# A change to a kernel

A Trainium2 kernel in raw Bass. Each change is traced through the code before it is run; then its result is given, and at the end why.

## The inputs

From the reference program:

~~~python
D_MODEL = 1024
BATCH = 1
SEQ = 256
DEPTH = 1
GLA_HEADS = 4
GLA_DK = 64
GLA_DV = 128
GLA_RANK = 16
GLA_TAU = 16.0
GLA_CHUNK = 64
MOBA_HEADS = 8
MOBA_HD = 64
MOBA_BLOCK = 256
MOBA_TOPK = 3
MOBA_QCHUNK = 64
ROPE_THETA = 10000.0
MIX_WIDTH = GLA_HEADS * GLA_DV + MOBA_HEADS * MOBA_HD
IN_SPLITS = (GLA_HEADS * GLA_DK, GLA_HEADS * GLA_DK, GLA_HEADS * GLA_DV, GLA_HEADS * GLA_DV,
             GLA_RANK, MOBA_HEADS * MOBA_HD, MOBA_HEADS * MOBA_HD, MOBA_HEADS * MOBA_HD)
IN_WIDTH = sum(IN_SPLITS)
PEER_HEADS = 8
PEER_NKEYS = 128
PEER_N = PEER_NKEYS * PEER_NKEYS
PEER_QDIM = 256
PEER_TOPK = 16
PEER_TOKCHUNK = 128
EPS = 1e-6
DEPTH_2 = 2
PLE_DIM = 256
BLOCK = 128
SB_HEADS = 8
SB_DIM = 64
SB_WIDTH = SB_HEADS * SB_DIM
HG_HEADS = 4
HG_DK = 128
HG_DV = 128
HG_QK = HG_HEADS * HG_DK
HG_V = HG_HEADS * HG_DV
HG_CHUNK = 64
AB_SPLITS = [SB_WIDTH] * 3 + [HG_QK] * 2 + [HG_V] * 2
AB_IN = sum(AB_SPLITS)
AB_OUT = SB_WIDTH + HG_V
SW_HEADS = 16
SW_KV_HEADS = 4
def setup_inputs(seed=0):
    out = dict(first_inputs(seed))
    for name, value in second_inputs(seed + 1).items():
        if name != "x":
            out[name + "_2"] = value
    return out
def setup_inputs(seed=0):
    import zlib
    import numpy as np
    out = dict(_drawn_inputs(seed))
    spreads = {}
    factors = {'gla_b_alpha': 2.838,
     'gla_out_norm_w': 4.944,
     'moba_q_norm_w': 8.0,
     'moba_k_norm_w': 8.0,
     'mix_scale': 5.554,
     'norm2_w': 25.589,
     'mix_norm_2': 3.925,
     'hg_out_norm_2': 7.07,
     'q_norm_2': 8.0,
     'k_norm_2': 8.0,
     'sinks_2': 64.0,
     'ffn_norm_2': 3.456,
     'ffn_conv_b_2': 3.612,
     'ple_norm_2': 64.0,
     'rel_bias_2': 4.992}
    for name, (base, spread) in spreads.items():
        noise = np.random.default_rng([zlib.crc32(name.encode()), seed]).standard_normal(out[name].shape)
        drawn = base * np.exp(spread * noise) if base else spread * noise
        out[name] = __import__('jax').numpy.asarray(drawn.astype(out[name].dtype))
    for name, factor in factors.items():
        out[name] = (out[name] * factor).astype(out[name].dtype)
    return out
~~~

## The kernel

This version passes the check below. Parts that the changes do not touch are left out, as marked.

~~~python
from contextlib import ExitStack
import numpy as np
import concourse.bass as bass
from concourse import mybir
F32 = mybir.dt.float32
F32R = mybir.dt.float32r
U32 = mybir.dt.uint32
ALU = mybir.AluOpType
ACT = mybir.ActivationFunctionType
AX = mybir.AxisListType.X
P = 128
D = 1024
S = 256
TT = S // P
KC = D // P
EPS = 1e-6
NEG = -1e30
GH, GDK, GDV, GRANK, CH = 4, 64, 128, 16, 64
# ... lines 19 to 21 left out
SWH, SWKV, WIN, NBUCK = 16, 4, 128, 32
DFF = 2816
FT = DFF // P
PLE = 256
LEVELS = [1, 2, 4, 8, 16, 32]
BANK = 512
# ... lines 28 to 37 left out
SW_UNITS = 4
# ... lines 39 to 44 left out
J, N = {}, {}
_at = 0
for _name, _n in PLAN:
    J[_name], N[_name] = _at, _n
    _at += _n
END = {k: J[k] + N[k] for k in J}
# ... lines 51 to 54 left out
def shape_constants():
# ... lines 56 to 58 left out
    cols, at = [], {}
# ... lines 60 to 94 left out
def build(nc, a, out, at):
    ctx = ExitStack()
    with ctx:
        sems = {}
        def sem(name):
            if name not in sems:
                sems[name] = ctx.enter_context(nc.semaphore(name))
            return sems[name]
        def sb(name, shape, dt=F32):
            return ctx.enter_context(nc.sbuf_tensor(name, shape, dt))
        SLOT, HALF = 4096, 2048
        O_RAW, O_HI, O_LO, O_SCR, O_XN, O_X, O_T, O_PROJ, O_A, O_B, O_END = np.cumsum(
# ... lines 107 to 109 left out
        def place(name, shape, col, dt=F32):
            return nc.alloc_sbuf_tensor_at(name, shape, dt, offset=base + 4 * col)
        RAW = place("weights_raw", [P, 2 * SLOT], O_RAW)
        WHI = place("weights_hi", [P, 2 * SLOT], O_HI, F32R)
        WLO = place("weights_lo", [P, 2 * SLOT], O_LO, F32R)
        ROWS = place("expert_rows", [P, 6 * SLOT], O_RAW)
        SCR = place("scratch", [P, 4096], O_SCR)
        XN = place("x_norm", [P, TT, D], O_XN)
        X = place("x_res", [P, TT, D], O_X)
        T = place("work_t", [P, KC * S], O_T)
        XHI = place("x_normT_hi", [P, KC, S], O_T, F32R)
        XLO = place("x_normT_lo", [P, KC, S], O_B + 2048, F32R)
        PROJ = place("proj", [P, 7168], O_PROJ)
        HHI = place("hidden_hi", [P, FT, S], O_PROJ, F32R)
        HLO = place("hidden_lo", [P, FT, S], O_SCR, F32R)
        A = place("work_a", [P, 4096], O_A)
# ... lines 126 to 129 left out
        VEC = sb("vec_cols", [P, 72])
        CONV = sb("conv_cols", [P, 2, 4 * 2 * FT])
        GAIN = sb("gain_rows", [P, 2 * GDV + 4 * HD])
        ALB = sb("alpha_bias", [P, GH * GDK])
        SINK = sb("sink_rows", [P, SWH])
        SS = sb("stats", [P, 104])
        PS = ctx.enter_context(nc.psum_tensor("ps", [P, 8, BANK], F32))
        def const(name):
            o, n = at[name]
            return C[:, o:o + n]
# ... lines 140 to 144 left out
        LB_GAIN, HG_GAIN = GAIN[:, 0:GDV], GAIN[:, GDV:2 * GDV]
        QK_GAIN = [GAIN[:, 2 * GDV + n * HD:2 * GDV + (n + 1) * HD] for n in range(4)]
        proj_in = PROJ[:, 0:6144].rearrange("p (t n) -> p t n", t=TT)
        proj_ab = PROJ[:, 0:7168].rearrange("p (t n) -> p t n", t=TT)
# ... lines 149 to 154 left out
        PT = A[:, 2048:4096].rearrange("p (b t) -> p b t", t=P)
        M0, M1, M2 = (ROWS[:, n * SLOT:(n + 1) * SLOT] for n in (1, 3, 5))
        ST = M1[:, 0:1536].rearrange("p (c h v) -> p c h v", c=3, h=4)
        KSC = M1[:, 1536:3072].rearrange("p (c n) -> p c n", c=3)
        LEV = SCR[:, 3328:4096].rearrange("p (l t) -> p l t", l=6)
        AT = M2[:, 0:1024].rearrange("p (t h n) -> p t h n", t=TT, h=4)
# ... lines 161 to 166 left out
        gG, gE, gB_, gS = (M0[:, n * 512:(n + 1) * 512] for n in range(4))
        gKST = T[:, 1024:1536].rearrange("p (t n) -> p t n", t=TT)
# ... lines 169 to 208 left out
        Z1 = A[:, 2048:3072].rearrange("p (h t) -> p h t", h=8)
        L0 = B[:, 0:2048].rearrange("p (h t) -> p h t", h=8)
        L1 = B[:, 2048:3072].rearrange("p (h t) -> p h t", h=8)
# ... lines 212 to 218 stand in the diff
        hKST = T[:, 0:1024].rearrange("p (t n) -> p t n", t=TT)
        hSF = T[:, 1024:2048].rearrange("p (t n) -> p t n", t=TT)
        CT = A[:, 0:2048].rearrange("p (q n) -> p q n", q=4)
# ... lines 222 to 224 left out
        bias_scratch = nc.dram_tensor("bias_scratch", (SWH, P * PER), F32, kind="Internal").ap()
        pe_done, evac_done = sem("pe_done"), sem("evac_done")
# ... lines 227 to 232 stand in the diff
            return m[:, c0:c0 + n].rearrange("(c p) n -> p c n", p=P)
        w_in, ab_in, c_in = a["w_in"][0], a["ab_w_in_2"][0], a["c_w_in_2"][0]
# ... lines 235 to 242 left out
        RING = 4
# ... lines 244 to 258 left out
        for name, n, (h, size), src in PIECES:
# ... lines 260 to 266 left out
            if name.startswith("down"):
                w.used = (sem("down_used"), (FP - 1) * int(name[-1]) + n + 1) if n < FP - 1 else (pe_done, END[name])
# ... lines 269 to 277 left out
        def part(t, w, c=KC):
# ... lines 279 to 294 left out
        def _(sp):
            def free(name, n):
                for b in pieces[name, n].before:
                    sp.wait_ge(hi_ready[pieces[b].h], pieces[b].count)
                    sp.wait_ge(lo_ready[pieces[b].h], pieces[b].count)
            def load(name, n):
                w = pieces[name, n]
                free(name, n)
                sp.dma_start(part(RAW, w, w.src.shape[1]), w.src).then_inc(raw_loaded[w.h], 16)
            sp.dma_start(X[:, :, :], a["x"][0].rearrange("(t p) d -> p t d", p=P)).then_inc(sem("x_loaded"), 16)
            sp.dma_start(C[:, :], a["c_small"]).then_inc(sem("const_loaded"), 16)
            rows = [("norm1_w", 8), ("mix_norm_2", 16), ("ffn_norm_2", 16), ("ple_norm_2", 16), ("mix_scale", 8)]
            r = 0
            for name, n in rows:
                sp.dma_start(VROW[r:r + n, :], a[name].rearrange("l (c p) -> (l c) p", p=P)).then_inc(sem("vec_loaded"), 16)
                r += n
            load("win", 0)
            for l in range(2):
                taps = a["ffn_conv_2"][l].rearrange("k (c p) -> (k c) p", p=P)
                sp.dma_start(CROW[2 * l][:, :], taps[0:4 * FT, :]).then_inc(sem("conv_loaded"), 16)
                sp.dma_start(CROW[2 * l + 1][0:2 * FT, :], taps[4 * FT:6 * FT, :]).then_inc(sem("conv_loaded"), 16)
                sp.dma_start(CROW[2 * l + 1][2 * FT:4 * FT, :],
                             a["ffn_conv_b_2"][l:l + 1, :].rearrange("k (c p) -> (k c) p", p=P)).then_inc(sem("conv_loaded"), 16)
            sp.dma_start(OH, a["c_onehot"]).then_inc(sem("rel_loaded"), 16)
            sp.dma_start(RB, a["rel_bias_2"]).then_inc(sem("rel_loaded"), 16)
            sp.dma_start(OUTSIDE, a["c_outside"]).then_inc(sem("rel_loaded"), 16)
            load("win", 1)
            sp.dma_start(W_GR, cols512(w_in, 1536, GRANK)).then_inc(sem("gr_loaded"), 16)
            sp.dma_start(W_ALPHA, a["gla_w_alpha"][0]).then_inc(sem("gr_loaded"), 16)
            for dst, src in ((LB_GAIN, a["gla_out_norm_w"]), (HG_GAIN, a["hg_out_norm_2"]), (QK_GAIN[0], a["moba_q_norm_w"]),
                             (QK_GAIN[1], a["moba_k_norm_w"]), (QK_GAIN[2], a["q_norm_2"]), (QK_GAIN[3], a["k_norm_2"]),
                             (ALB[:, :], a["gla_b_alpha"]), (SINK[:, :], a["sinks_2"])):
                sp.dma_start(dst, src[0].partition_broadcast(P)).then_inc(sem("gain_loaded"), 16)
            sp.dma_start(SCR[:, 3328:4096], a["c_levels"]).then_inc(sem("levels_loaded"), 16)
            for n in range(2, 4):
                load("win", n)
            sp.wait_ge(evac_done, END["relb"])
            sp.dma_start(bias_scratch.rearrange("h (t u) -> h t u", u=PER),
                         BROW[:, 0:PER].unsqueeze(1).broadcast_to([SWH, P, PER])).then_inc(sem("bias_written"), 16)
            for n in range(4, 6):
                load("win", n)
# ... lines 336 to 341 stand in the diff
            sp.wait_ge(evac_done, END["mb_O1"])
            sp.dma_start(N2W, a["norm2_w"][0].partition_broadcast(P)).then_inc(sem("n2w_loaded"), 16)
            sp.dma_start(SKN, a["peer_subkeys"][0].rearrange("h q k d -> k (h q) d")).then_inc(sem("subkeys_loaded"), 16)
            for n in range(2, 4):
                load("query", n)
            sp.wait_ge(sem("dots_done"), 4 * UNITS)
# ... lines 348 to 350 left out
            sp.wait_ge(pe_done, END["hg_L5"])
            sp.wait_ge(sem("h_bexp"), 1)
            load("about", 1)
            def ffn_loads(l):
                def load_up(h, col):
                    src = up_w[l].rearrange("(c p) (g n) -> p c g n", p=P, g=2)
                    dst = RAW[:, h * HALF:(h + 1) * HALF].rearrange("p (c g n) -> p c g n", c=KC, g=2)
                    for g in range(2):
                        sp.dma_start(dst[:, :, g, :], src[:, :, g, bass.ds(col, P)]).then_inc(raw_loaded[h], 16)
# ... lines 360 to 364 left out
                with sp.Fori(1, UP_BODIES) as i:
                    for q in range(RING):
                        w = pieces[f"up{l}", q]
                        sp.wait_ge(hi_ready[w.h], i + (w.count - 1))
                        sp.wait_ge(lo_ready[w.h], i + (w.count - 1))
# ... lines 370 to 375 left out
            def ple_loads(l):
                sp.dma_start(PIN[:, l], a["p_2"][l, 0].rearrange("(t p) n -> p t n", p=P)).then_inc(sem("p_loaded"), 16)
# ... lines 378 to 383 left out
            sp.wait_ge(sem("bias_written"), 16)
            sp.wait_ge(pe_done, END["down0"])
# ... lines 386 to 391 left out
            for t in range(TT):
                sp.wait_ge(sem("x_final"), t + 1)
                sp.dma_start(out[0, t * P:(t + 1) * P, :], X[:, t, :]).then_inc(sem("out_written"), 16)
            sp.wait_ge(sem("out_written"), 16 * TT)
        @block.gpsimd
# ... lines 397 to 403 stand in the diff
            for n in range(2):
                split("query", n)
            def unit(u, q, first=False):
                def hold(s, value):
                    pool.wait_ge(sem(s), value)
                    if not isinstance(value, int):
                        pool.sem_inc(sem("gather_holds"))
# ... lines 411 to 435 left out
            unit(0, 0, first=True)
            unit(1, 1)
            with pool.Fori(1, UNITS // 2) as i:
                unit(i * 2, 0)
                unit(i * 2 + 1, 1)
# ... lines 441 to 446 stand in the diff
            for l in range(2):
                for n in range(RING):
                    split(f"up{l}", n)
                def hidden(i, tiles):
                    for q in range(tiles):
# ... lines 452 to 459 left out
                        pool.tensor_tensor(lo, g, hi.bitcast(F32), ALU.subtract).then_inc(sem("hidden_ready"), 1)
# ... lines 461 to 471 left out
        def _(act):
# ... lines 473 to 478 left out
            def root(dst, src, n):
                root_no[0] += 1
                act.wait_ge(sem("sumsq_ready"), root_no[0])
                nc.scalar.activation(dst, src, ACT.Sqrt, bias=eps_col, scale=1.0 / n).then_inc(rstd, 1)
# ... lines 483 to 492 stand in the diff
            rstd_no = [0]
            def norm(k, between=()):
                root(SS[:, 2:4], SS[:, 0:2], D)
# ... lines 496 to 502 stand in the diff
            def split(name, n):
                split_hi(act, act.copy, name, n)
            eps_col = SS[:, 95:96]
# ... lines 506 to 516 left out
            def exp_unit(t, sink=None):
                u, cols = att_no[0], (t + 1) * P
                att_no[0] += 1
                neg_max = ATT(u)[:, 8:16]
                act.wait_ge(sem("att_max"), u + 1)
                for h in range(8):
                    w = PB[u % 2][:, h * cols:(h + 1) * cols]
                    ins = nc.scalar.activation(w, w, ACT.Exp, bias=neg_max[:, h:h + 1])
# ... lines 525 to 530 stand in the diff
            nc.scalar.activation(gB_, gB_, ACT.Exp, scale=-1.0).then_inc(sem("g_exp"), 1)
            nc.scalar.activation(gS, gS, ACT.Exp).then_inc(sem("g_exp"), 1)
            act.wait_ge(evac_done, END["gla_dec"])
# ... lines 534 to 539 stand in the diff
            split("wout", 1)
            x_hi(J["mix0"], MIX_COL[0])
            sqrt_table()
# ... lines 543 to 551 left out
            def diag(u, b, wait=True):
                act.wait_ge(sem("weights_ready"), u * 4 + (b + 1))
                if wait:
# ... lines 555 to 558 left out
            def act_unit(u, first=False, last=False):
                for b in range(4):
                    gelu(u, b)
                    if b > 0:
                        diag(u, b - 1, wait=not (first and b <= 2))
# ... lines 564 to 585 left out
            hq, hf, hg = proj_ab[:, :, 1536:2048], proj_ab[:, :, 2048:2560], proj_ab[:, :, 3072:3584]
# ... lines 587 to 590 left out
            nc.scalar.activation(hq, hq, ACT.Silu).then_inc(sem("h_silu"), 1)
            act.wait_ge(evac_done, END["ab"])
            nc.scalar.activation(hg, hg, ACT.Silu).then_inc(sem("h_silu"), 1)
# ... lines 594 to 599 left out
            nc.scalar.activation(hSF, hSF, ACT.Exp).then_inc(sem("h_sufexp"), 1)
            nc.scalar.activation(hT0, hBT, ACT.Exp).then_inc(sem("h_bexp"), 1)
# ... lines 602 to 614 left out
            def act_ffn(l, k):
# ... lines 616 to 620 left out
                def step(i, tiles, more):
                    def silu(q):
                        act.wait_ge(evac_done, i * RING + (j0 + q + 1))
                        nc.scalar.activation(CT[:, q, 0:S], CT[:, q, 0:S], ACT.Silu).then_inc(sem("silu_done"), 1)
                    for q in range(tiles):
                        act.wait_ge(pe_done, i * RING + (j0 + q + 1))
                        for g in range(2):
                            ins = nc.scalar.activation(CT2(q, g, S), PS[:, (j0 + q) % 8, g * S:(g + 1) * S], ACT.Identity,
                                                       bias=CONV[:, l, bass.ds(i * RING + (3 * 2 * FT + g * FT + q), 1)],
                                                       scale=CONV[:, l, bass.ds(i * RING + (2 * 2 * FT + g * FT + q), 1)])
                        ins.then_inc(sem("tap2_done"), 1)
                        if more is None:
                            w = pieces[f"up{l}", q]
                            act.wait_ge(raw_loaded[w.h], i * 32 + (w.landed + 32))
                            act.copy(WHI[:, w.cols], RAW[:, w.cols]).then_inc(hi_ready[w.h], 1)
                        else:
                            split(*more[q])
                        if q:
                            silu(q - 1)
                    silu(tiles - 1)
                    act.wait_ge(sem("hidden_ready"), i * RING + (FT * l + tiles))
# ... lines 642 to 653 left out
            def act_ple(l, k):
                norm(k)
                split(f"proj{l}", 0)
                act.wait_ge(evac_done, END[f"gate{l}"])
# ... lines 658 to 664 left out
            norm(5)
            split("c", 2)
            for n in range(2):
                root(SS[:, 56 + 16 * n:72 + 16 * n], SS[:, 8 + 16 * n:24 + 16 * n], HD)
# ... lines 669 to 676 stand in the diff
        @block.vector
        def _(v):
            own, counts = [0], {}
            def step(ins, s=None, wait=True):
                s = s or "dve_chain"
                counts[s] = counts.get(s, 0) + 1
                ins.then_inc(sem(s), 1)
                if wait:
                    v.wait_ge(sem(s), counts[s])
            def bank(j):
                v.wait_ge(pe_done, j + 1)
                return PS[:, j % 8, :]
            def freed(ins, j, wait=False):
                ins.then_inc(evac_done, 1)
                if wait:
                    v.wait_ge(evac_done, j + 1)
            def bc(ap, n, axis=2):
                x = ap.unsqueeze(axis)
                shape = list(x.shape)
                shape[axis] = n
                return x.broadcast_to(shape)
# ... lines 698 to 702 left out
            def transposed(j, n, dst, col=None):
                for m in range(n):
                    src = bank(j + m)[:, :].rearrange("p (c t) -> p c t", c=2)
# ... lines 706 to 710 left out
                v.wait_ge(evac_done, j + n)
            def key_pairs(j, n, dst):
                for m in range(n):
                    src = bank(j + m).rearrange("p (c t) -> p c t", c=2)
# ... lines 715 to 717 left out
                    freed(ins, j + m)
                v.wait_ge(evac_done, j + n)
            hi_no = [0]
            def x_lo(j, col=None):
                for m in range(4):
# ... lines 723 to 732 stand in the diff
            def norm(k, gain=None):
                if k == 0:
                    for t in range(TT):
                        step(nc.vector.tensor_tensor_reduce(out=XN[:, t], in0=X[:, t], in1=X[:, t], scale=1.0, scalar=0.0,
                                                            op0=ALU.mult, op1=ALU.add, accum_out=SS[:, t:t + 1]),
                             "sumsq_ready" if t == TT - 1 else None)
                else:
                    step(nc.vector.tensor_tensor(SS[:, 0:2], SS[:, 96:100:2], SS[:, 97:100:2], ALU.add), "sumsq_ready")
# ... lines 741 to 752 stand in the diff
                for m in range(n):
                    for t in range(TT):
                        freed(nc.vector.tensor_copy(dst[:, t, m * BANK:(m + 1) * BANK], bank(j + 2 * m + t)), j + 2 * m + t)
                    if m + 2 < n:
                        split_lo(v, name, m + 2)
                    if behind and m in behind:
                        v.wait_ge(evac_done, j + 2 * m + 2)
                        behind[m]()
                v.wait_ge(evac_done, j + 2 * n)
            def sum_squares(t, m):
                d, k = X[:, t, m * BANK:(m + 1) * BANK], 2 * t + m
                step(nc.vector.tensor_tensor_reduce(out=A[:, k * BANK:(k + 1) * BANK], in0=d, in1=d, scale=1.0, scalar=0.0,
                                                    op0=ALU.mult, op1=ALU.add, accum_out=SS[:, 96 + k:97 + k]), "sumsq_part",
                     wait=(k == 3))
# ... lines 767 to 781 left out
            freed(nc.vector.tensor_tensor(BROW, bank(J["relb"])[0:SWH, 0:384], OUTSIDE, ALU.add), J["relb"], wait=True)
            v.wait_ge(sem("gain_loaded"), 16 * 8)
            half = HD // 2
            def head_norms(view, n, ss, rs, gain, rope=False):
# ... lines 786 to 791 left out
                for t in range(TT):
# ... lines 793 to 802 left out
                    step(nc.vector.tensor_tensor(x1c, x1, cos, ALU.mult), wait=False)
                    step(nc.vector.tensor_tensor(x2s, x2, sin, ALU.mult), wait=False)
                    step(nc.vector.tensor_tensor(x2c, x2, cos, ALU.mult), wait=False)
                    step(nc.vector.tensor_tensor(x1s, x1, sin, ALU.mult))
                    step(nc.vector.tensor_tensor(x1, x1c, x2s, ALU.subtract), wait=False)
                    step(nc.vector.tensor_tensor(x2, x2c, x1s, ALU.add))
            def heads_of(proj, c0, n):
                return proj[:, :, c0:c0 + n * HD].rearrange("p t (h n) -> p t h n", n=HD)
            def moba_qk(n):
# ... lines 812 to 821 stand in the diff
                    step(nc.vector.tensor_tensor(SQ[:, t], OUTN[:, t], OUTN[:, t], ALU.mult), wait=(t == 1))
                step(nc.vector.tensor_reduce(SS[:, 8:16], SQ.rearrange("p t (h n) -> p (t h) n", n=GDV), AX, ALU.add), "sumsq_ready")
                step(nc.vector.tensor_tensor(OUTN, OUTN, gates, ALU.mult))
                reciprocal_root(SS[:, 16:24], SS[:, 16:24])
# ... lines 826 to 829 left out
            def logits(j, t, add, sink=None):
                u, cols = att_no[0], (t + 1) * P
# ... lines 832 to 834 left out
                for m in range(8 // per):
                    src = bank(j + m).rearrange("p (h s) -> p h s", h=per)
                    d = PB[u % 2][:, m * BANK:(m + 1) * BANK].rearrange("p (h s) -> p h s", h=per)
                    freed(nc.vector.scalar_tensor_tensor(out=d, in0=src, scalar=HD ** -0.5, in1=add(m * per, per, cols),
                                                         op0=ALU.mult, op1=ALU.add), j + m, m == 8 // per - 1)
                view = PB[u % 2][:, 0:8 * cols].rearrange("p (h s) -> p h s", h=8)
                step(nc.vector.tensor_reduce(st[:, 8:16], view, AX, ALU.max))
                if sink is not None:
# ... lines 843 to 849 stand in the diff
                v.wait_ge(sem("att_exp"), u + 1)
                view = PB[u % 2][:, 0:8 * nk * P].rearrange("p (h s) -> p h s", h=8)
                step(nc.vector.tensor_reduce(den, view, AX, ALU.add))
                if sinks is not None:
# ... lines 854 to 867 stand in the diff
                                          bc(ALB[:, :], TT, 1), ALU.add), J["alpha"], wait=True)
            step(nc.vector.scalar_tensor_tensor(out=gE, in0=gG, scalar=-1.0, in1=gG, op0=ALU.mult, op1=ALU.max), "g_abs")
# ... lines 870 to 878 left out
            freed(nc.vector.tensor_copy(gDECR, bank(J["gla_dec"])[:, 0:8]), J["gla_dec"], wait=True)
            logits(J["mb_L1"], 1, causal)
            q_, k_ = proj_in[:, :, 0:256], proj_in[:, :, 256:512]
            v.wait_ge(sem("g_exp"), 3)
# ... lines 883 to 892 stand in the diff
            for t in range(TT):
                j = J["gla_A"] + t
                freed(nc.vector.tensor_tensor(AT[:, t], bank(j).rearrange("p (h n) -> p h n", h=4), bc(cum, 4, 1), ALU.mult), j, True)
            v.wait_ge(sem("g_exp"), 4)
            gdec = DEC.rearrange("p (j c) -> p j c", j=2)
            for c in range(3):
                j = J["gla_U"] + c
                u = bank(j).rearrange("p (h n) -> p h n", h=4)
                freed(nc.vector.tensor_tensor(ST[:, c], u, bc(const("head_rows"), GDV), ALU.mult), j, True)
                for pair in range(2 if c else 0):
                    step(nc.vector.scalar_tensor_tensor(
# ... lines 904 to 912 stand in the diff
            for m in range(4):
                j = J["subk"] + m
                freed(nc.vector.tensor_copy(SKT[:, 4 * m:4 * m + 4, :], bank(j).rearrange("p (b t) -> p b t", b=4)), j)
            v.wait_ge(sem("n2w_loaded"), 16)
            norm(1, gain=N2W)
            def routed(u, q):
# ... lines 919 to 945 left out
                nc.vector.scalar_tensor_tensor(out=r_idx[:, q], in0=r_i[:, 0], scalar=float(NKEYS), in1=r_i[:, 1],
                                               op0=ALU.mult, op1=ALU.add).then_inc(sem("idx_ready"), 1)
                then(nc.vector.memset(SS[:, 6:7], 0.0))
                nc.vector.memset(SS[:, 7:8], 0.0).then_inc(sem("top_ready"), 1)
# ... lines 950 to 1008 left out
            hq, hf, hi, hg = (proj_ab[:, :, 1536 + 512 * n:2048 + 512 * n] for n in range(4))
# ... lines 1010 to 1033 left out
                step(nc.vector.tensor_tensor(l, l, bc(const("before"), 8, 1), ALU.mult), "sb_plus")
# ... lines 1035 to 1037 left out
            def relative(n):
                L, bt, e, _, _ = level(n)
                ref = bt[:, :, L - 1:L].broadcast_to([P, 4 * S // (2 * L), 2 * L])
                step(nc.vector.tensor_tensor(e, bt, ref, ALU.subtract), "h_rel")
            def operands(n):
                L, _, e, qv, kv = level(n)
# ... lines 1044 to 1062 stand in the diff
                d = A[:, m * BANK:(m + 1) * BANK]
                freed(nc.vector.tensor_tensor(d, d, bank(j), ALU.subtract), j, m == 5)
# ... lines 1065 to 1088 stand in the diff
                freed(nc.vector.tensor_copy(ST[:, c], bank(j).rearrange("p (h n) -> p h n", h=4)), j, True)
                for h in range(4 if c else 0):
# ... lines 1091 to 1099 stand in the diff
            def vec_ffn(l, k):
                norm(k)
                j0 = J[f"up{l}"]
                def conv(i, tiles, more):
                    for q in range(tiles):
                        v.wait_ge(sem("tap2_done"), i * RING + (FT * l + q + 1))
                        for tap in (1, 0):
# ... lines 1107 to 1115 left out
                            ins.then_inc(sem("tap1_done") if tap else evac_done, 1)
                        if more is None:
                            w = pieces[f"up{l}", q]
                            v.wait_ge(hi_ready[w.h], i + (w.count + 1))
                            nc.vector.tensor_tensor(WLO[:, w.cols], RAW[:, w.cols], WHI[:, w.cols].bitcast(F32),
                                                    ALU.subtract).then_inc(lo_ready[w.h], 1)
# ... lines 1122 to 1131 left out
            def vec_ple(l, k):
                norm(k)
                j = J[f"pT{l}"]
                src = bank(j).rearrange("p (c t) -> p c t", c=2)
# ... lines 1136 to 1154 left out
            def window_k():
                keys = heads_of(proj_c, 1024, SWKV)
# ... lines 1157 to 1163 left out
            first = att_no[0]
            def window_logits(u):
                def biased(h0, n, cols, base=8 * (u % 2)):
                    return BIAS[:, base + h0:base + h0 + n, 2 * P - cols:2 * P]
                logits(J[f"sw_L{u}"], u // 2, biased, sink=SINK[:, 8 * (u % 2):8 * (u % 2) + 8])
            window_logits(0)
            for u in range(SW_UNITS):
# ... lines 1171 to 1177 stand in the diff
            vec_ple(1, 7)
        @block.tensor
        def _(pe):
            def bank(j):
                if j >= 8:
                    pe.wait_ge(evac_done, j - 7)
                return PS[:, j % 8, :]
            def transposes(j, blocks):
                b = bank(j)
# ... lines 1187 to 1201 stand in the diff
                return pe.matmul(o, x[1], w[0], start=False, stop=last)
            def xs(c, rows):
                return XHI[:, c, rows], XLO[:, c, rows]
# ... lines 1205 to 1208 left out
            def dense(name, chunks, ready):
                pe.wait_ge(evac_done, ready)
# ... lines 1211 to 1219 left out
            pe.transpose(PS[:, J["vecs"], 0:64], VROW[0:64, :], ident[0:64, 0:64]).then_inc(pe_done, 1)
# ... lines 1221 to 1226 left out
            pe.matmul(PS[0:SWH, J["relb"], 0:384], RB, OH, start=True, stop=True).then_inc(pe_done, 1)
# ... lines 1228 to 1235 left out
            def updates(j, count, kcols, values):
                for c in range(3):
                    pe.wait_ge(sem("kst_ready"), 3 * count + c + 1)
# ... lines 1239 to 1243 left out
                pe.wait_ge(sem("state_ready"), count + 1)
# ... lines 1245 to 1261 left out
            def logits(j, t, pair, variant):
                cols = (t + 1) * P
# ... lines 1264 to 1271 left out
            def attended(u, jp, jo, t, values):
                nk = t + 1
                pe.wait_ge(sem("att_exp"), u + 1)
                for m in range(2 * nk):
                    transposes(jp + m, [PB[u % 2][:, (4 * m + n) * P:(4 * m + n + 1) * P] for n in range(4)])
                pe.wait_ge(evac_done, jp + 2 * nk)
                b = bank(jo)
                for h in range(8):
                    for k in range(nk):
                        ins = pe.matmul(b[:, h * HD:(h + 1) * HD], PT[:, h * nk + k, :], values(k, h),
                                        start=(k == 0), stop=(k == nk - 1))
                ins.then_inc(pe_done, 1)
# ... lines 1284 to 1290 left out
            pe.wait_ge(evac_done, END["gr"])
# ... lines 1292 to 1314 left out
            pe.wait_ge(evac_done, END["gla_T"])
# ... lines 1316 to 1320 left out
                ins.then_inc(pe_done, 1)
            updates(J["gla_U"], 0, lambda c, h: KSC[:, c, (h // 2) * P:(h // 2 + 1) * P], gla_values)
# ... lines 1323 to 1329 stand in the diff
                transposes(J["subk"] + m, [SKN[:, 4 * m + n, :] for n in range(4)])
            norm(1)
            pe.wait_ge(evac_done, END["norm1"])
# ... lines 1333 to 1341 left out
            def scores(m):
                t, h0 = m // 4, (m % 4) * 2
                pe.wait_ge(evac_done, query_job(h0 + 1) + 1)
# ... lines 1345 to 1402 left out
            pe.wait_ge(sem("h_silu"), 1)
# ... lines 1404 to 1421 left out
            for m in range(2):
                b = bank(J["sb_C"] + 4 + m)
                pe.matmul(b, incl, B[:, 2048 + m * BANK:2048 + (m + 1) * BANK], start=True, stop=True).then_inc(pe_done, 1)
# ... lines 1425 to 1448 left out
            updates(J["hg_U"], 1, lambda c, h: KSC[:, c, h * P:(h + 1) * P], hgrn_values)
            level(5)
# ... lines 1451 to 1457 stand in the diff
                pe.wait_ge(evac_done, END[f"norm{k}"])
                j0 = J[f"up{l}"]
                def up_tiles(i, tiles):
                    for q in range(tiles):
# ... lines 1462 to 1464 left out
                        pe.wait_ge(evac_done, i * RING + (j0 + q - RING + 1))
# ... lines 1466 to 1474 left out
                for n in range(FP):
                    pe.wait_ge(sem("hidden_ready"), FT * l + 2 * n + 2)
                    hi, lo = split_weights(f"down{l}", n, 2)
                    for t in range(TT):
                        if n == 0 and t == 1:
                            pe.wait_ge(evac_done, END[f"up{l}"])
                        for r in range(2):
                            c = 2 * n + r
                            rows = slice(t * P, (t + 1) * P)
                            for m in range(2):
                                cols = slice(m * BANK, (m + 1) * BANK)
# ... lines 1486 to 1491 left out
            def ple(l, k):
# ... lines 1493 to 1497 left out
                pe.wait_ge(evac_done, END[f"pT{l}"])
                for t in range(TT):
                    rows = slice(t * P, (t + 1) * P)
                    for m in range(2):
                        cols = slice(m * BANK, (m + 1) * BANK)
# ... lines 1503 to 1517 left out
            for u in range(SW_UNITS):
                if u + 1 < SW_UNITS:
                    window_logits(u + 1)
                g = u % 2
# ... lines 1522 to 1528 stand in the diff
_INS = ['x', 'norm1_w', 'w_in', 'gla_w_alpha', 'gla_b_alpha', 'gla_out_norm_w', 'moba_q_norm_w', 'moba_k_norm_w',
        'mix_scale', 'w_out', 'norm2_w', 'peer_w_query', 'peer_subkeys', 'peer_u', 'peer_v', 'p_2', 'mix_norm_2',
        'ab_w_in_2', 'hg_out_norm_2', 'ab_w_out_2', 'c_w_in_2', 'q_norm_2', 'k_norm_2', 'sinks_2',
# ... lines 1532 to 1549 left out
~~~

## The check

Each version is built for the chip and then run in the instruction-level simulator with its race detector on. The run must end, and the outputs must be finite and agree with the reference within bounds. A version can fail by a data race, a semaphore race, a deadlock, NaN or inf, wrong values, a read of memory that it has not written, or a refusal by the build. The simulator fills memory that was never written with NaN and refuses most reads of bytes that still belong to an earlier tile.

## Change 1, to the kernel above

~~~diff
--- before.py
+++ after.py
@@ -212,7 +212,7 @@
         hBT, hKT, hE0, hE1 = (M0[:, n * 1024:(n + 1) * 1024] for n in range(4))
         hQT = M1[:, 3072:4096]
         hQB = B[:, 3072:4096]
-        hTMP = M2[:, 3072:4096].rearrange("p (t h n) -> p t h n", t=TT, h=4)
+        hTMP = [x.rearrange("p (t h n) -> p t h n", t=TT, h=4) for x in (M2[:, 3072:4096], SCR[:, 0:1024])]
         hLN = SCR[:, 0:1024].rearrange("p (t n) -> p t n", t=TT)
         hT0 = SCR[:, 1024:2048]
         hKK = A[:, 3072:4096].rearrange("p (t n) -> p t n", t=TT)
@@ -227,6 +227,7 @@
         raw_loaded = [sem(f"raw_loaded{h}") for h in range(4)]
         hi_ready = [sem(f"hi_ready{h}") for h in range(4)]
         lo_ready = [sem(f"lo_ready{h}") for h in range(4)]
+        xn_ready = [sem(f"xn_ready{t}") for t in range(TT)]
         u_loaded = [sem(f"u_loaded{n}") for n in range(NU)]
         v_loaded = [sem(f"v_loaded{n}") for n in range(NV)]
         def cols512(m, c0, n=512):
@@ -336,6 +337,7 @@
             load("wout", 0)
             sp.wait_ge(pe_done, END["gla_A"])
             sp.wait_ge(sem("g_exp"), 4)
+            sp.wait_ge(sem("keys_decayed"), 1)
             load("wout", 1)
             for n in range(2):
                 load("query", n)
@@ -397,7 +399,21 @@
         def _(pool):
             def split(name, n):
                 split_lo(pool, name, n)
+            def chunk_keys(keys, decay, width, part):
+                pool.tensor_tensor(keys, part, decay, ALU.mult).then_inc(sem("keys_decayed"), 1)
+                pool.wait_ge(sem("keys_decayed"), 1 if width == 256 else 2)
+                for c in range(3):
+                    rows = const("chunk_rows")[:, c % 2:c % 2 + 1].broadcast_to([P, width])
+                    pool.tensor_tensor(KSC[:, c, 0:width], keys[:, c // 2], rows, ALU.mult).then_inc(sem("kst_ready"), 1)
+            def gated_gain(gain, gates):
+                for t in range(TT):
+                    g4 = gates[:, t].rearrange("p (h n) -> p h n", n=GDV)
+                    pool.tensor_tensor(g4, g4, gain.unsqueeze(1).broadcast_to([P, 4, GDV]), ALU.mult).then_inc(sem("gates_gained"), 1)
             split("win", 1)
+            pool.wait_ge(sem("g_exp"), 3)
+            chunk_keys(gKST, gS.rearrange("p (t n) -> p t n", t=TT), 256, proj_in[:, :, 256:512])
+            pool.wait_ge(sem("silu_gate"), 1)
+            gated_gain(LB_GAIN, proj_in[:, :, 1024:1536])
             split("wout", 0)
             pool.wait_ge(sem("mixed"), TT)
             split("wout", 1)
@@ -441,6 +457,17 @@
             pool.wait_ge(pe_done, END["peer"])
             for n in range(2):
                 split("ab", n)
+            pool.wait_ge(sem("h_sufexp"), 1)
+            chunk_keys(hKST, hSF, 512, hKK)
+            pool.wait_ge(evac_done, END["hg_T"])
+            pool.wait_ge(sem("h_bexp"), 1)
+            pool.tensor_tensor(hQB, hQT, hT0, ALU.mult).then_inc(sem("h_qb"), 1)
+            pool.wait_ge(sem("h_silu"), 2)
+            gated_gain(HG_GAIN, proj_ab[:, :, 3072:3584])
+            for n in range(len(LEVELS) - 1):
+                pool.wait_ge(sem("level_masked"), n + 1)
+                pool.tensor_tensor(AT, AT, hTMP[n % 2], ALU.add).then_inc(sem("level_added"), 1)
+                pool.wait_ge(sem("level_added"), n + 1)
             split("about", 0)
             pool.wait_ge(sem("mixed"), 2 * TT)
             split("about", 1)
@@ -483,10 +510,12 @@
             def x_hi(j, col=None):
                 for m in range(4):
                     act.wait_ge(pe_done, j + m + 1)
-                    for c in range(2):
+                    if col is None:
+                        ins = act.copy(XHI[:, 2 * m:2 * m + 2, :], PS[:, (j + m) % 8, :].rearrange("p (c t) -> p c t", c=2))
+                    for c in range(0 if col is None else 2):
                         f = 2 * m + c
                         ins = nc.scalar.activation(XHI[:, f, :], PS[:, (j + m) % 8, c * S:(c + 1) * S], ACT.Copy,
-                                                   scale=1.0 if col is None else VEC[:, col + f:col + f + 1])
+                                                   scale=VEC[:, col + f:col + f + 1])
                     ins.then_inc(sem("x_hi_ready"), 1)
             def sqrt_table():
                 nc.scalar.activation(SS[:, 94:95], eps_col, ACT.Sqrt)
@@ -496,7 +525,9 @@
                 if NORM_COL[k] is not None:
                     rstd_no[0] += 1
                     act.wait_ge(sem("rstd_ready"), rstd_no[0])
-                    nc.scalar.activation(XN[:, 1], X[:, 1], ACT.Copy, scale=SS[:, 3:4]).then_inc(sem("xn_ready"), 1)
+                    for m in range(2):
+                        cols = slice(m * BANK, (m + 1) * BANK)
+                        nc.scalar.activation(XN[:, 1, cols], X[:, 1, cols], ACT.Copy, scale=SS[:, 3:4]).then_inc(xn_ready[1], 1)
                 for piece in between:
                     split(*piece)
                 x_hi(J[f"norm{k}"], NORM_COL[k])
@@ -525,6 +556,11 @@
                 ins.then_inc(sem("att_exp"), 1)
                 if sink:
                     nc.scalar.activation(ATT(u)[:, 0:8], ATT(u)[:, 0:8], ACT.Exp).then_inc(sem("sink_exp"), 1)
+            def keys_first(j, t):
+                for m in range(2 * (t + 1)):
+                    act.wait_ge(pe_done, j + m + 1)
+                    act.wait_ge(evac_done, j + m)
+                    act.copy(PT[:, 4 * m:4 * m + 4, :], PS[:, (j + m) % 8, :].rearrange("p (b t) -> p b t", b=4)).then_inc(evac_done, 1)
             exp_unit(0)
             act.wait_ge(evac_done, END["gla_cum"])
             nc.scalar.activation(gE, gB_, ACT.Exp).then_inc(sem("g_exp"), 1)
@@ -534,6 +570,8 @@
             nc.scalar.activation(DEC, gDECR, ACT.Exp).then_inc(sem("g_exp"), 1)
             exp_unit(1)
             nc.scalar.activation(proj_in[:, :, 1024:1536], proj_in[:, :, 1024:1536], ACT.Silu).then_inc(sem("silu_gate"), 1)
+            keys_first(J["mb_P0"], 0)
+            keys_first(J["mb_P1"], 1)
             split("wout", 0)
             sqrt_table()
             root(SS[:, 16:24], SS[:, 8:16], GDV)
@@ -669,8 +707,11 @@
             root(SS[:, 48:56], SS[:, 40:48], HD)
             for n in range(2):
                 split("cout", n)
+            exp_unit(0, sink=True)
             for u in range(SW_UNITS):
-                exp_unit(u // 2, sink=True)
+                if u + 1 < SW_UNITS:
+                    exp_unit((u + 1) // 2, sink=True)
+                keys_first(J[f"sw_P{u}"], u // 2)
             x_hi(J["mix2"])
             act_ffn(1, 6)
             act_ple(1, 7)
@@ -723,10 +764,13 @@
                     src = bank(j + m)
                     hi_no[0] += 1
                     v.wait_ge(sem("x_hi_ready"), hi_no[0])
-                    for c in range(2):
+                    if col is None:
+                        ins = nc.vector.tensor_tensor(XLO[:, 2 * m:2 * m + 2, :], src.rearrange("p (c t) -> p c t", c=2),
+                                                      XHI[:, 2 * m:2 * m + 2, :].bitcast(F32), ALU.subtract)
+                    for c in range(0 if col is None else 2):
                         f = 2 * m + c
                         ins = nc.vector.scalar_tensor_tensor(out=XLO[:, f, :], in0=src[:, c * S:(c + 1) * S],
-                                                             scalar=1.0 if col is None else VEC[:, col + f:col + f + 1],
+                                                             scalar=VEC[:, col + f:col + f + 1],
                                                              in1=XHI[:, f, :].bitcast(F32), op0=ALU.mult, op1=ALU.subtract)
                     freed(ins, j + m)
                 v.wait_ge(evac_done, j + 4)
@@ -741,12 +785,14 @@
                 norm_no[0] += 1
                 v.wait_ge(sem("root_done"), norm_no[0])
                 step(nc.vector.reciprocal(SS[:, 2:4], SS[:, 2:4]), None if gain is not None else "rstd_ready")
-                if gain is None:
-                    step(nc.vector.tensor_scalar(XN[:, 0], X[:, 0], SS[:, 2:3], None, ALU.mult), "xn_ready", False)
-                else:
+                for m in range(2):
+                    cols = slice(m * BANK, (m + 1) * BANK)
+                    if gain is None:
+                        step(nc.vector.tensor_scalar(XN[:, 0, cols], X[:, 0, cols], SS[:, 2:3], None, ALU.mult), "xn_ready0", False)
+                        continue
                     for t in range(TT):
-                        step(nc.vector.scalar_tensor_tensor(out=XN[:, t], in0=X[:, t], scalar=SS[:, 2 + t:3 + t], in1=gain,
-                                                            op0=ALU.mult, op1=ALU.mult), "xn_ready", False)
+                        step(nc.vector.scalar_tensor_tensor(out=XN[:, t, cols], in0=X[:, t, cols], scalar=SS[:, 2 + t:3 + t],
+                                                            in1=gain[:, cols], op0=ALU.mult, op1=ALU.mult), f"xn_ready{t}", False)
                 x_lo(J[f"norm{k}"], NORM_COL[k])
             def evac_cols(name, n, dst, behind=None):
                 j = J[name]
@@ -812,10 +858,6 @@
                 head_norms(heads_of(proj_in, 1536 + 512 * n, 8), 8, SS[:, 8 + 16 * n:24 + 16 * n],
                            SS[:, 56 + 16 * n:72 + 16 * n], QK_GAIN[n], rope=True)
             evac_cols("win", 6, proj_in, {3: lambda: moba_qk(0), 4: lambda: moba_qk(1)})
-            def gated_gain(gain, gates):
-                for t in range(TT):
-                    g4 = gates[:, t].rearrange("p (h n) -> p h n", n=GDV)
-                    step(nc.vector.tensor_tensor(g4, g4, bc(gain, 4, 1), ALU.mult))
             def head_norm(first_job, gates, dst):
                 for t in range(TT):
                     freed(nc.vector.tensor_copy(OUTN[:, t], bank(first_job + t)), first_job + t, True)
@@ -843,7 +885,7 @@
                     step(nc.vector.tensor_tensor(st[:, 8:16], st[:, 8:16], sink, ALU.max))
                     step(nc.vector.tensor_tensor(st[:, 0:8], sink, st[:, 8:16], ALU.subtract))
                 step(nc.vector.tensor_scalar(st[:, 8:16], st[:, 8:16], -1.0, None, ALU.mult), "att_max")
-            def attended(u, jp, jo, t, dst, sinks=None):
+            def attended(u, jo, t, dst, sinks=None):
                 nk = t + 1
                 st = ATT(u)
                 den = st[:, 16:24]
@@ -854,14 +896,12 @@
                     v.wait_ge(sem("sink_exp"), sinks)
                     step(nc.vector.tensor_tensor(den, den, st[:, 0:8], ALU.add))
                 step(nc.vector.reciprocal(den, den))
-                for m in range(2 * nk):
-                    freed(nc.vector.tensor_copy(PT[:, 4 * m:4 * m + 4, :], bank(jp + m).rearrange("p (b t) -> p b t", b=4)), jp + m)
                 src = bank(jo).rearrange("p (h n) -> p h n", h=8)
                 freed(nc.vector.tensor_tensor(dst.rearrange("p (h n) -> p h n", h=8), src, bc(den, HD), ALU.mult), jo, True)
             def causal(h0, n, cols):
                 return bc(causal_add[:, 2 * P - cols:2 * P], n, 1)
             def moba_out(t):
-                attended(t, J[f"mb_P{t}"], J[f"mb_O{t}"], t, XN[:, t, 512:1024])
+                attended(t, J[f"mb_O{t}"], t, XN[:, t, 512:1024])
             freed(nc.vector.tensor_copy(GRT, bank(J["gr"])[0:GRANK, 0:S]), J["gr"], wait=True)
             g2 = gG.rearrange("p (t n) -> p t n", t=TT)
             freed(nc.vector.tensor_tensor(g2, bank(J["alpha"]).rearrange("p (t n) -> p t n", t=TT),
@@ -883,10 +923,6 @@
             e3, n3, s3 = (x.rearrange("p (t n) -> p t n", t=TT) for x in (gE, gB_, gS))
             step(nc.vector.tensor_tensor(gKN, k_, n3, ALU.mult), "g_qk")
             step(nc.vector.scalar_tensor_tensor(out=q_, in0=q_, scalar=GDK ** -0.5, in1=e3, op0=ALU.mult, op1=ALU.mult), "g_qk")
-            step(nc.vector.tensor_tensor(gKST, k_, s3, ALU.mult))
-            for c in range(3):
-                step(nc.vector.tensor_scalar(KSC[:, c, 0:256], gKST[:, c // 2], const("chunk_rows")[:, c % 2:c % 2 + 1], None,
-                                             ALU.mult), "kst_ready", wait=False)
             key_pairs(J["gla_T"], 1, gKZT)
             transposed(J["gla_T"] + 1, 1, gQT)
             moba_out(0)
@@ -904,9 +940,8 @@
                         out=ST[:, c, 2 * pair:2 * pair + 2], in0=ST[:, c - 1, 2 * pair:2 * pair + 2],
                         scalar=gdec[:, pair, c:c + 1], in1=ST[:, c, 2 * pair:2 * pair + 2],
                         op0=ALU.mult, op1=ALU.add), "state_ready" if c == 2 and pair == 1 else None)
-            v.wait_ge(sem("silu_gate"), 1)
-            gated_gain(LB_GAIN, proj_in[:, :, 1024:1536])
             moba_out(1)
+            v.wait_ge(sem("gates_gained"), TT)
             head_norm(J["gla_O"], proj_in[:, :, 1024:1536], XN[:, :, 0:512])
             x_lo(J["mix0"], MIX_COL[0])
             add_residual(J["wout"])
@@ -1044,19 +1079,23 @@
                 v.wait_ge(sem("h_relexp"), 2 * n + 2)
                 step(nc.vector.tensor_tensor(e[:, :, L:2 * L], e[:, :, L:2 * L], qv[:, :, L:2 * L], ALU.mult), "h_lev", False)
                 step(nc.vector.tensor_tensor(e[:, :, 0:L], e[:, :, 0:L], kv[:, :, 0:L], ALU.mult), "h_lev")
-            def add_level(n):
+            def mask_level(n):
+                if n >= 2:
+                    v.wait_ge(sem("level_added"), n - 1)
                 for t in range(TT):
                     j = J[f"hg_L{n}"] + t
-                    freed(nc.vector.tensor_tensor(hTMP[:, t], bank(j).rearrange("p (h n) -> p h n", h=4),
+                    freed(nc.vector.tensor_tensor(hTMP[n % 2][:, t], bank(j).rearrange("p (h n) -> p h n", h=4),
                                                   bc(LEV[:, n], 4, 1), ALU.mult), j, t == 1)
-                step(nc.vector.tensor_tensor(AT, AT, hTMP, ALU.add), "state_ready" if n == len(LEVELS) - 1 else None)
+                if n < len(LEVELS) - 1:
+                    v.sem_inc(sem("level_masked"))
+                else:
+                    v.wait_ge(sem("level_added"), n)
+                    step(nc.vector.tensor_tensor(AT, AT, hTMP[n % 2], ALU.add), "state_ready")
             for t in range(TT):
                 j = J["hg_D"] + t
                 freed(nc.vector.tensor_tensor(AT[:, t], bank(j).rearrange("p (h n) -> p h n", h=4), bc(ident, 4, 1), ALU.mult), j, True)
             relative(0)
             relative(1)
-            v.wait_ge(sem("h_sufexp"), 1)
-            step(nc.vector.tensor_tensor(hKST, hKK, hSF, ALU.mult))
             operands(0)
             for m in range(6):
                 j = J["sb_C"] + m
@@ -1065,24 +1104,20 @@
             for z in (Z0[:, :, 0:P], Z1):
                 step(nc.vector.tensor_tensor(z, z, bc(const("before_add"), 8, 1), ALU.add), "sb_arg", False)
             operands(1)
-            add_level(0)
+            mask_level(0)
             relative(2)
-            for c in range(3):
-                step(nc.vector.tensor_scalar(KSC[:, c], hKST[:, c // 2], const("chunk_rows")[:, c % 2:c % 2 + 1], None,
-                                             ALU.mult), "kst_ready", wait=False)
-            v.wait_ge(sem("h_bexp"), 1)
-            step(nc.vector.tensor_tensor(hQB, hQT, hT0, ALU.mult), "h_qb")
             operands(2)
-            add_level(1)
+            mask_level(1)
             relative(3)
             for t in range(TT):
                 j = J["sb_O"] + t
                 freed(nc.vector.tensor_copy(XN[:, t, 0:512], bank(j)), j)
             for n in (3, 4, 5):
                 operands(n)
-                add_level(n - 1)
+                mask_level(n - 1)
                 if n < 5:
                     relative(n + 1)
+            v.wait_ge(sem("h_bexp"), 1)
             hdec = hT0.rearrange("p (h c i) -> p h c i", h=4, c=4)
             for c in range(3):
                 j = J["hg_U"] + c
@@ -1091,9 +1126,8 @@
                     step(nc.vector.scalar_tensor_tensor(out=ST[:, c, h], in0=ST[:, c - 1, h],
                                                         scalar=hdec[:, h, c, CH - 1:CH], in1=ST[:, c, h],
                                                         op0=ALU.mult, op1=ALU.add), wait=(h == 3))
-            add_level(5)
-            v.wait_ge(sem("h_silu"), 2)
-            gated_gain(HG_GAIN, hg)
+            mask_level(5)
+            v.wait_ge(sem("gates_gained"), 2 * TT)
             head_norm(J["hg_O"], hg, XN[:, :, 512:1024])
             x_lo(J["mix1"])
             add_residual(J["about"])
@@ -1171,7 +1205,7 @@
                 if u + 1 < SW_UNITS:
                     window_logits(u + 1)
                 t, g = u // 2, u % 2
-                attended(first + u, J[f"sw_P{u}"], J[f"sw_O{u}"], t, XN[:, t, g * 512:(g + 1) * 512], sinks=u + 1)
+                attended(first + u, J[f"sw_O{u}"], t, XN[:, t, g * 512:(g + 1) * 512], sinks=u + 1)
             x_lo(J["mix2"])
             add_residual(J["cout"])
             vec_ffn(1, 6)
@@ -1187,15 +1221,17 @@
                 for n, src in enumerate(blocks):
                     ins = pe.transpose(b[:, n * P:(n + 1) * P], src, ident)
                 ins.then_inc(pe_done, 1)
-            def norm_T(j, src=None):
-                s = src if src is not None else XN
+            def mixed_T(j):
                 for m in range(4):
-                    transposes(j + m, [s[:, t, (2 * m + c) * P:(2 * m + c + 1) * P] for c in range(2) for t in range(TT)])
+                    transposes(j + m, [XN[:, t, (2 * m + c) * P:(2 * m + c + 1) * P] for c in range(2) for t in range(TT)])
             xn_no = [0]
             def norm(k):
-                xn_no[0] += TT
-                pe.wait_ge(sem("xn_ready"), xn_no[0])
-                norm_T(J[f"norm{k}"])
+                for m in range(4):
+                    if m % 2 == 0:
+                        xn_no[0] += 1
+                        for t in range(TT):
+                            pe.wait_ge(xn_ready[t], xn_no[0])
+                    transposes(J[f"norm{k}"] + m, [XN[:, t, (2 * m + c) * P:(2 * m + c + 1) * P] for c in range(2) for t in range(TT)])
             def product(o, x, w, first, last):
                 pe.matmul(o, x[0], w[0], start=first, stop=False)
                 pe.matmul(o, x[0], w[1], start=False, stop=False)
@@ -1323,7 +1359,7 @@
             moba_out(1)
             outputs(J["gla_O"], 0, gla_values, lambda t, h, par: gQT[:, h // 2, t * P + par * CH:t * P + (par + 1) * CH])
             pe.wait_ge(sem("mixed"), TT)
-            norm_T(J["mix0"])
+            mixed_T(J["mix0"])
             dense("wout", 2, END["mix0"])
             pe.wait_ge(sem("subkeys_loaded"), 16)
             for m in range(4):
@@ -1451,7 +1487,7 @@
             pe.wait_ge(sem("h_qb"), 1)
             outputs(J["hg_O"], 1, hgrn_values, lambda t, h, par: hQB[:, h * S + t * P + par * CH:h * S + t * P + (par + 1) * CH])
             pe.wait_ge(sem("mixed"), 2 * TT)
-            norm_T(J["mix1"])
+            mixed_T(J["mix1"])
             dense("about", 2, END["mix1"])
             def ffn(l, k):
                 norm(k)
@@ -1522,7 +1558,7 @@
                 attended(TT + u, J[f"sw_P{u}"], J[f"sw_O{u}"], u // 2,
                          lambda k, h, g=g: proj_c[:, k, 1280 + ((8 * g + h) // 4) * HD:1280 + ((8 * g + h) // 4 + 1) * HD])
             pe.wait_ge(evac_done, END["sw_O3"])
-            norm_T(J["mix2"])
+            mixed_T(J["mix2"])
             dense("cout", 2, END["mix2"])
             ffn(1, 6)
             ple(1, 7)
~~~

### Trace

1. Hunks in order.
 - `hTMP` becomes a pair: M2[3072:4096] and SCR[0:1024].
 - `xn_ready` becomes two semaphores, `xn_ready0` and `xn_ready1`.
 - SP adds a wait on `keys_decayed` before `load("wout", 1)`.
 - Pool gains `chunk_keys` (gKST/hKST in T, KSC in M1), `gated_gain`, the hQB product and five `AT += hTMP` adds.
 - ACT `x_hi` copies a whole bank when there is no column; XN[:,1] is written in halves; `keys_first` evacuates P jobs into PT; the sw exp units move one ahead.
 - DVE `x_lo` uses one `tensor_tensor`; norm writes halves; `attended` loses its PT copies; `gated_gain`, gKST/hKST, KSC and hQB go; `add_level` becomes `mask_level`; the `h_bexp` wait moves.
 - PE norm waits per half; `norm_T` becomes `mixed_T`.

2. Norm halves. Is every increment counted? For gain None, DVE gives `xn_ready0` two increments (m=0,1) and ACT gives `xn_ready1` two. For norm 1 with N2W, DVE loops m then t, so each semaphore gets two, and ACT skips because its guard is `NORM_COL[k] is not None`. PE raises `xn_no` at m=0 and m=2. Norm 0 therefore waits for 1, then 2; norm 1 for 3, then 4. Transposes m=0,1 read columns 0:512, and m=2,3 read 512:1024, which matches the halves. `step(..., "xn_ready0")` and `sem(f"xn_ready{t}")` name the same semaphore. The change of producer on `xn_ready1` between norms is ordered, since norm 1 on DVE follows the `wout` residual and ACT's next norm follows `rstd_ready`.

3. Whole-bank x_hi/x_lo. A bank is 512 fp32, so "p (c t)" with c=2 gives [P,2,256], the shape of `XHI[:, 2m:2m+2, :]`. DVE has one PSUM input, and the other is SBUF. `x_hi_ready` still rises once per bank, before DVE reads it, so ACT and DVE do not meet in the bank.

4. `keys_first`, t=0 then t=1. `evac_done` now has two producers. Can a DVE increment satisfy a wait meant for ACT? ACT waits `pe_done >= j+m+1` and `evac_done >= j+m`, so all earlier jobs are evacuated, and m=1 also waits on ACT's own m=0. The next DVE increment is for O, behind `bank(jo)`. PE issues O's matmuls only after `pe.wait_ge(evac_done, jp + 2 * nk)`. For mb_P0, the preceding DVE job is gla_T+1, whose `transposed` ends by waiting. For mb_P1, the preceding jobs are the gla_U ones. The increments are totally ordered.

5. PT and PB reuse. Can ACT overwrite PT while PE reads it? ACT for u+1 waits for pe_done of P(u+1), and that count includes O(u). The Trainium skill states that matmuls complete in program order, so O(u)'s reads are over. Can DVE overwrite PB[u%2] with logits(u+2) before PE transposed it? DVE's attended(u) waits for pe_done of O(u), later than those transposes. Both close.

6. ACT order as a deadlock. At sw: exp0, exp1, keys P0, exp2, keys P1, exp3, keys P2, keys P3. exp1 needs DVE `window_logits(1)`, which precedes attended(0) on DVE. exp2 needs `window_logits(2)`, after DVE attended(0), which needs P0 evacuated; ACT has done that. The last trip skips the exp. In the first phase, ACT runs exp1, silu, P0, P1, then `split("wout", 0)`. PE reaches mb_P1 needing kst_ready from Pool and gla evacuations from DVE, neither of which needs wout. Nothing cycles.

7. Pool, GLA part. Does `g_exp >= 3` cover gS? It is the third increment (gE, gB_, gS). `k_` is only read by DVE (`gKN`); DVE writes just `q_`. The reader of gS ends before `keys_decayed` reaches 1, and SP waits on that before loading wout 1 into RAW slot 1, where M0 lies. That wait replaces the ordering once given by DVE. gKST lies in T, shared with XHI, but gla_cum has been evacuated after win and gr on PE, so XHI reads are over. KSC goes from M1 1536:3072; the later x_hi and splits follow PE's use through `kst_ready`. The operands are 256 wide on both sides and all in SBUF, legal for Pool.
 The product and its three KSC reads are separated by `pool.wait_ge(sem("keys_decayed"), 1 ...)`, as the skill's warning about consecutive Pool instructions would ask.

8. Gates. `gated_gain` waits `silu_gate` 1. ACT's silu sits after exp_unit(1), itself behind DVE, which waited for all eight gain loads; LB_GAIN is therefore loaded. DVE waits `gates_gained >= 2` before `head_norm`, then 4 in the second block. Pool does not reach wout 0 until then, and PE needs wout only after `mixed`. SP's query loads may lag, but no earlier PE job needs them.

9. Pool, HGRN part. `h_sufexp` guards hSF; the second `keys_decayed` wait is 2. `kst_ready` goes to 4,5,6, PE's `3 * count + c + 1` with count 1. hQB waits for hg_T evacuation (hQT) and `h_bexp` (hT0), and `h_qb` reaches 1 for PE. DVE's `h_bexp` wait is kept before `hdec`. Could hKST in T[0:1024] or hQB in B[3072:4096] be written too early, since Pool no longer trails DVE's hg_D? Apart from `L0` and `L1`, the sb operands in T or B, if any, are in left-out lines. hSF already needs the XHI half above it, and ab jobs come before hg ones, so XHI is over; an earlier overlap with those sb buffers cannot be read here.

10. Level adds by hand. mask 0 writes hTMP[0], then `v.sem_inc`. Is that sequencer increment early? The t=1 `freed(..., wait)` waits evac_done for both t first, so both writes have landed. Pool adds, level_added=1. mask 1 writes SCR[0:1024] with no wait; its old tenant hLN belongs to the log stage before the cumulative sums, whose results level 1 already depends on. SCR 1024:2048 (hT0) and 3328:4096 (LEV) do not overlap it. mask 2 waits level_added 1 and reuses hTMP[0]. mask 4 waits 3. mask 5 waits 4 to reuse hTMP[1], then 5 before the last DVE add, which raises `state_ready`. Pool's adds are chained by `level_added`, and the first AT is ordered by hg_D's waits before `level_masked`. No race or stall.

11. Later reuse after HGRN. `load("about", 1)` overwrites M0 after hg_L5 and h_bexp; Pool reads no M0 buffer there (hQT is M1, hT0 SCR, hTMP M2/SCR). A is reused by the residual after DVE's `gates_gained` wait, by which time Pool has finished with hKK. XHI for mix1 follows `mixed`, after PE's use of KSC. Closed.

12. Weighing. Every printed counter, order and shape closes. The riskiest new access is Pool's early write of hKST (and of hQB), closed in the printed lines by `pool.wait_ge(sem("h_sufexp"), 1)` and the hg_T/h_bexp waits, with left-out sb buffers the remaining doubt; a data race there would be the likeliest failure. The forecast is a pass.

Verdict before the run: it passes the check (chance of passing: 75 in 100).

### Result

The version passed the check.

## Why change 1 passed

A near version failed with a data race:

~~~text
RaceCondition: Single-core race (core 0)
WRITE(weights_raw_49) without proper synchronization with prior op READ(expert_rows_52) which is Pool instruction #7, but this WRITE is only synchronized with Pool instructions through #6. The current op is SDMA packets on HWDGE queue of SP (qSPDynamicHW) engines 0,1,2,3,4,5,6,7,8,9,10,11,12,13,14,15 (#35 on engine 0).
Prior Instruction I-460 :  PL TensorTensor wait:S[g_exp]>=3 out=[dt.float32@work_t_56_set+1024:[[2048, 128], [1, 512]]] in=[dt.float32@proj_59_set+256:[[7168, 128], [3072, 2], [1, 256]], dt.float32@expert_rows_52_set+5632:[[24576, 128], [1, 512]]] op=AluOpType.mult  update:S[keys_decayed]++1
[cut]
~~~

From that version to this one:

~~~diff
--- before.py
+++ after.py
@@ -338,4 +338,5 @@
             sp.wait_ge(pe_done, END["gla_A"])
             sp.wait_ge(sem("g_exp"), 4)
+            sp.wait_ge(sem("keys_decayed"), 1)
             load("wout", 1)
             for n in range(2):
~~~

The place that the near version breaks is slot reuse around `load("wout", 1)`. `weights_raw` and `expert_rows` both start at `O_RAW`. M0 is `expert_rows` 4096 to 8191, so `gS` starts at 4096 + 3·512 = 5632, the offset in the message. Change 1 hands the read of `gS` to Pool: `pool.tensor_tensor(keys, part, decay, ALU.mult).then_inc(sem("keys_decayed"), 1)`.

SP's two older waits do not cover that read. `sp.wait_ge(sem("g_exp"), 4)` shows only that ACT's exponentials ended. `sp.wait_ge(pe_done, END["gla_A"])` covered it while DVE did the product, ahead of its gla_T evacuations, on which PE waits with `pe.wait_ge(evac_done, END["gla_T"])`. Pool is outside that chain. `sp.wait_ge(sem("keys_decayed"), 1)` restores the order, since the first increment is attached to the reading instruction itself.

The near version lacks just that line. The message names the pair: I-460, Pool instruction #7, reading `expert_rows_52_set+5632`, against an SP write of `weights_raw_49` synchronized with Pool only through #6. It does not name the load; `wout` 1 is likely, as the line stands directly before it.

Rule, from message and code: a DMA may overwrite bytes only after a wait or an explicit drain that follows every engine's last read.

On a chip. No chip run of this version is shown, and a pass in the simulator leaves that open.

The trace in hindsight. The forecast was right. Step 7 decided it: SP "waits on that before loading wout 1 into RAW slot 1, where M0 lies".

Step 7 is false in "follow PE's use through `kst_ready`". Pool increments `kst_ready` on writing KSC, so it says nothing of PE's reads. What orders `split("wout", 1)` on ACT is the `root` before it, whose `sumsq_ready` comes from `head_norm` after the gla_O jobs; and `x_hi` writes XHI in T, not KSC. Step 7 also overreaches on the warning about consecutive Pool instructions: the Trainium skill's GPSIMD page asks for that wait where a different core wrote the partitions, and here the product and its KSC readers all cover the same 128 partitions, so each core reads only what it wrote itself.

Step 12 ranks hKST and hQB as riskiest; the near run shows the `gS` read was the exposed one. Steps 4 and 5 rest on job order in a left-out `PLAN`. Step 9's doubt about sb buffers is settled for the simulator by the pass.

To carry over. When a read of an overlaid buffer moves to another engine, check that the DMA reusing those bytes has a wait that follows the new reader's read, directly or through other engines, since waits that covered the old engine need not cover it.
